# PSUM tile packing for the input transposes and the warm-up matmuls at the start of the first projection

A Trainium2 kernel in Tile, reviewed for correctness before it was run.

## The reference

~~~python
import math
import jax
import jax.numpy as jnp
from jax import lax
import numpy as np
D_MODEL = 2048
BATCH = 1
SEQ = 256
DEPTH = 1
DEC_BATCH = 8
DEC_SEQ = 1
PAST_LEN = 1024
PAGE_SIZE = 128
MEM_LEN = 256
CHUNK = 128
G_GROUPS = 8
G_WIDTH = 768
G_GDIM = G_WIDTH // G_GROUPS
SWA_HEADS = 12
SWA_KV = 4
SWA_HD = 64
SWA_WIDTH = SWA_HEADS * SWA_HD
SWA_KV_WIDTH = SWA_KV * SWA_HD
WINDOW = 128
QBLOCK = 128
MEM_HEADS = 4
MEM_HD = 128
MEM_WIDTH = MEM_HEADS * MEM_HD
N_BRANCH = 3
D_FF = 5632
CONV_W = 3
EPS = 1e-6
N_IN = 2 * G_WIDTH + SWA_WIDTH + 2 * SWA_KV_WIDTH + MEM_WIDTH + N_BRANCH * D_MODEL
kernel_name = 'hybrid_gmlp_swa_mem_convffn_step'
def rmsnorm(x, g):
    xf = x.astype(jnp.float32)
    y = xf * lax.rsqrt(jnp.mean(xf * xf, axis=-1, keepdims=True) + EPS)
    return (y * g.astype(jnp.float32)).astype(x.dtype)
def alibi_slopes(n):
    p = 2 ** int(math.floor(math.log2(n)))
    base = [2.0 ** (-8.0 * (i + 1) / p) for i in range(p)]
    extra = [2.0 ** (-8.0 * (2 * i + 1) / (2 * p)) for i in range(n - p)]
    return jnp.asarray(base + extra, dtype=jnp.float32)
def gmlp_spatial(v, ws, bs):
    B, T, _ = v.shape
    L = min(CHUNK, T)
    nc = -(-T // L)
    tp = nc * L
    if tp > T:
        v = jnp.pad(v, ((0, 0), (0, tp - T), (0, 0)))
    vr = v.reshape(B, nc, L, G_GROUPS, G_GDIM)
    w = jnp.tril(ws[:, :L, :L])
    m = jnp.einsum('gts,bnsgc->bntgc', w, vr) + jnp.transpose(bs[:, :L])[None, None, :, :, None]
    return m.reshape(B, tp, G_WIDTH)[:, :T]
def swa_attention(q, k, v, prefix_k, prefix_v, start, sinks, slopes):
    B, T = q.shape[0], q.shape[1]
    G = SWA_HEADS // SWA_KV
    P = prefix_k.shape[1]
    if P < WINDOW:
        padw = ((0, 0), (WINDOW - P, 0), (0, 0), (0, 0))
        prefix_k = jnp.pad(prefix_k, padw)
        prefix_v = jnp.pad(prefix_v, padw)
    kcat = jnp.concatenate([prefix_k.astype(k.dtype), k], axis=1)
    vcat = jnp.concatenate([prefix_v.astype(v.dtype), v], axis=1)
    new_k_buf = kcat[:, T:]
    new_v_buf = vcat[:, T:]
    qb = min(QBLOCK, T)
    nb = -(-T // qb)
    tp = nb * qb
    if tp > T:
        q = jnp.pad(q, ((0, 0), (0, tp - T), (0, 0), (0, 0)))
        kcat = jnp.pad(kcat, ((0, 0), (0, tp - T), (0, 0), (0, 0)))
        vcat = jnp.pad(vcat, ((0, 0), (0, tp - T), (0, 0), (0, 0)))
    kw = WINDOW + qb
    idx = jnp.arange(nb)[:, None] * qb + jnp.arange(kw)[None, :]
    kb = kcat[:, idx]
    vb = vcat[:, idx]
    qr = q.reshape(B, nb, qb, SWA_KV, G, SWA_HD)
    s = jnp.einsum('bnqkgd,bnskd->bnkgqs', qr, kb).astype(jnp.float32) * (SWA_HD ** -0.5)
    qpos = start + jnp.arange(tp).reshape(nb, qb)
    kpos = start - WINDOW + idx
    dist = qpos[:, :, None] - kpos[:, None, :]
    valid = (dist >= 0) & (dist <= WINDOW) & (kpos[:, None, :] >= 0)
    bias = -slopes.reshape(SWA_KV, G)[None, :, :, None, None] * dist[:, None, None].astype(jnp.float32)
    s = jnp.where(valid[:, None, None], s + bias, -jnp.inf)
    sink = jnp.broadcast_to(sinks.astype(jnp.float32).reshape(1, 1, SWA_KV, G, 1, 1), s.shape[:-1] + (1,))
    p = jax.nn.softmax(jnp.concatenate([s, sink], axis=-1), axis=-1)[..., :-1]
    o = jnp.einsum('bnkgqs,bnskd->bnqkgd', p.astype(vb.dtype), vb)
    return o.reshape(B, tp, SWA_WIDTH)[:, :T], new_k_buf, new_v_buf
def memory_attention(q, mk, mv):
    B, T = q.shape[0], q.shape[1]
    s = jnp.einsum('bthd,bmhd->bhtm', q, mk.astype(q.dtype)).astype(jnp.float32) * (MEM_HD ** -0.5)
    p = jax.nn.softmax(s, axis=-1).astype(q.dtype)
    return jnp.einsum('bhtm,bmhd->bthd', p, mv.astype(q.dtype)).reshape(B, T, MEM_WIDTH)
def layer_forward(x, start, swa_pk, swa_pv, mem_k, mem_v, conv_prefix, slopes,
                  norm_mix_g, w_in, gmlp_norm_g, gmlp_ws, gmlp_bs, attn_sinks,
                  w_br_g, w_br_a, w_br_m, w_out, norm_ffn_g, w_up, conv_w, conv_b, w_down):
    B, T, _ = x.shape
    xn = rmsnorm(x, norm_mix_g)
    z = xn @ w_in
    c1 = G_WIDTH
    c2 = c1 + G_WIDTH
    c3 = c2 + SWA_WIDTH
    c4 = c3 + SWA_KV_WIDTH
    c5 = c4 + SWA_KV_WIDTH
    c6 = c5 + MEM_WIDTH
    zu, zv, zq, zk, zvv, zm, zg = jnp.split(z, [c1, c2, c3, c4, c5, c6], axis=-1)
    u = jax.nn.gelu(zu)
    vg = rmsnorm(jax.nn.gelu(zv), gmlp_norm_g)
    o_g = u * gmlp_spatial(vg, gmlp_ws, gmlp_bs)
    c0 = ((start + T - 1) // CHUNK) * CHUNK - start
    v_rows = vg[:, c0:]
    q = zq.reshape(B, T, SWA_HEADS, SWA_HD)
    k = zk.reshape(B, T, SWA_KV, SWA_HD)
    v = zvv.reshape(B, T, SWA_KV, SWA_HD)
    o_a, kbuf, vbuf = swa_attention(q, k, v, swa_pk, swa_pv, start, attn_sinks, slopes)
    o_m = memory_attention(zm.reshape(B, T, MEM_HEADS, MEM_HD), mem_k, mem_v)
    gates = jax.nn.sigmoid(zg.astype(jnp.float32)).astype(x.dtype).reshape(B, T, N_BRANCH, D_MODEL)
    merged = (gates[:, :, 0] * (o_g @ w_br_g) + gates[:, :, 1] * (o_a @ w_br_a)
              + gates[:, :, 2] * (o_m @ w_br_m))
    x = x + merged @ w_out
    h = rmsnorm(x, norm_ffn_g) @ w_up
    hc = jnp.concatenate([conv_prefix.astype(h.dtype), h], axis=1)
    hconv = conv_b
    for j in range(CONV_W):
        hconv = hconv + hc[:, j:j + T] * conv_w[j]
    a, b = jnp.split(hconv, 2, axis=-1)
    x = x + (jax.nn.gelu(a) * b) @ w_down
    conv_buf = hc[:, -(CONV_W - 1):]
    return x, kbuf, vbuf, v_rows, conv_buf
def setup_inputs(seed: int = 0) -> dict:
    key = jax.random.key(seed)
    ks = jax.random.split(key, 32)
    def nrm(k, shape, scale):
        return jax.random.normal(k, shape, jnp.float32) * scale
    win_buf = min(WINDOW, PAST_LEN)
    return {
        'x_prompt': nrm(ks[0], (BATCH, SEQ, D_MODEL), 1.0),
        'x_sample': nrm(ks[1], (DEC_BATCH, DEC_SEQ, D_MODEL), 1.0),
        'cache_swa_k': nrm(ks[2], (DEPTH, DEC_BATCH, win_buf, SWA_KV, SWA_HD), 1.0),
        'cache_swa_v': nrm(ks[3], (DEPTH, DEC_BATCH, win_buf, SWA_KV, SWA_HD), 1.0),
        'cache_mem_k': nrm(ks[4], (DEPTH, DEC_BATCH, MEM_LEN, MEM_HEADS, MEM_HD), 1.0),
        'cache_mem_v': nrm(ks[5], (DEPTH, DEC_BATCH, MEM_LEN, MEM_HEADS, MEM_HD), 1.0),
        'state_conv': nrm(ks[6], (DEPTH, DEC_BATCH, CONV_W - 1, 2 * D_FF), 1.0),
        'mem_prompt': nrm(ks[7], (BATCH, MEM_LEN, D_MODEL), 1.0),
        'norm_mix_g': 1.0 + nrm(ks[8], (DEPTH, D_MODEL), 0.02),
        'w_in': nrm(ks[9], (DEPTH, D_MODEL, N_IN), D_MODEL ** -0.5),
        'gmlp_norm_g': 1.0 + nrm(ks[10], (DEPTH, G_WIDTH), 0.02),
        'gmlp_ws': nrm(ks[11], (DEPTH, G_GROUPS, CHUNK, CHUNK), 0.5 * CHUNK ** -0.5),
        'gmlp_bs': 1.0 + nrm(ks[12], (DEPTH, G_GROUPS, CHUNK), 0.02),
        'attn_sinks': nrm(ks[13], (DEPTH, SWA_HEADS), 0.5),
        'mem_norm_g': 1.0 + nrm(ks[14], (DEPTH, D_MODEL), 0.02),
        'w_mem_kv': nrm(ks[15], (DEPTH, D_MODEL, 2 * MEM_WIDTH), D_MODEL ** -0.5),
        'w_br_g': nrm(ks[16], (DEPTH, G_WIDTH, D_MODEL), G_WIDTH ** -0.5),
        'w_br_a': nrm(ks[17], (DEPTH, SWA_WIDTH, D_MODEL), SWA_WIDTH ** -0.5),
        'w_br_m': nrm(ks[18], (DEPTH, MEM_WIDTH, D_MODEL), MEM_WIDTH ** -0.5),
        'w_out': nrm(ks[19], (DEPTH, D_MODEL, D_MODEL), D_MODEL ** -0.5),
        'norm_ffn_g': 1.0 + nrm(ks[20], (DEPTH, D_MODEL), 0.02),
        'w_up': nrm(ks[21], (DEPTH, D_MODEL, 2 * D_FF), D_MODEL ** -0.5),
        'conv_w': nrm(ks[22], (DEPTH, CONV_W, 2 * D_FF), CONV_W ** -0.5),
        'conv_b': nrm(ks[23], (DEPTH, 2 * D_FF), 0.02),
        'w_down': nrm(ks[24], (DEPTH, D_FF, D_MODEL), D_FF ** -0.5),
        'final_norm_g': 1.0 + nrm(ks[25], (D_MODEL,), 0.02),
    }
def reference(x_prompt, x_sample, cache_swa_k, cache_swa_v, cache_mem_k, cache_mem_v, state_conv,
              mem_prompt, norm_mix_g, w_in, gmlp_norm_g, gmlp_ws, gmlp_bs, attn_sinks, mem_norm_g,
              w_mem_kv, w_br_g, w_br_a, w_br_m, w_out, norm_ffn_g, w_up, conv_w, conv_b, w_down,
              final_norm_g):
    slopes = alibi_slopes(SWA_HEADS)
    xp = x_prompt
    xs = x_sample
    Bp = xp.shape[0]
    pk, pv, sk, sv, mkp, mvp, gvp, gvs, cvp, cvs = ([] for _ in range(10))
    zero_kv = jnp.zeros((Bp, 0, SWA_KV, SWA_HD), xp.dtype)
    zero_conv = jnp.zeros((Bp, CONV_W - 1, 2 * D_FF), xp.dtype)
    for l in range(DEPTH):
        lw = dict(norm_mix_g=norm_mix_g[l], w_in=w_in[l], gmlp_norm_g=gmlp_norm_g[l],
                  gmlp_ws=gmlp_ws[l], gmlp_bs=gmlp_bs[l], attn_sinks=attn_sinks[l],
                  w_br_g=w_br_g[l], w_br_a=w_br_a[l], w_br_m=w_br_m[l], w_out=w_out[l],
                  norm_ffn_g=norm_ffn_g[l], w_up=w_up[l], conv_w=conv_w[l], conv_b=conv_b[l],
                  w_down=w_down[l])
        mkv = rmsnorm(mem_prompt, mem_norm_g[l]) @ w_mem_kv[l]
        mk = mkv[..., :MEM_WIDTH].reshape(Bp, MEM_LEN, MEM_HEADS, MEM_HD)
        mv = mkv[..., MEM_WIDTH:].reshape(Bp, MEM_LEN, MEM_HEADS, MEM_HD)
        xp, kb, vb, gv, cb = layer_forward(xp, 0, zero_kv, zero_kv, mk, mv, zero_conv, slopes, **lw)
        pk.append(kb); pv.append(vb); mkp.append(mk); mvp.append(mv); gvp.append(gv); cvp.append(cb)
        xs, kb, vb, gv, cb = layer_forward(xs, PAST_LEN, cache_swa_k[l], cache_swa_v[l], cache_mem_k[l],
                                           cache_mem_v[l], state_conv[l], slopes, **lw)
        sk.append(kb); sv.append(vb); gvs.append(gv); cvs.append(cb)
    y_prompt = rmsnorm(xp, final_norm_g)
    y_sample = rmsnorm(xs, final_norm_g)
    return (y_prompt, y_sample, jnp.stack(pk), jnp.stack(pv), jnp.stack(sk), jnp.stack(sv),
            jnp.stack(mkp), jnp.stack(mvp), jnp.stack(gvp), jnp.stack(gvs), jnp.stack(cvp), jnp.stack(cvs))
_drawn_inputs = setup_inputs
def setup_inputs(seed=0):
    import zlib
    import numpy as np
    out = dict(_drawn_inputs(seed))
    spreads = {}
    factors = {'norm_mix_g': 2.766,
     'gmlp_norm_g': 21.27,
     'gmlp_bs': 21.907,
     'attn_sinks': 49.456,
     'mem_norm_g': 21.352,
     'norm_ffn_g': 8.039,
     'conv_b': 10.993,
     'final_norm_g': 20.107,
     'cache_mem_k': 5.028,
     'cache_mem_v': 4.705}
    for name, (base, spread) in spreads.items():
        noise = np.random.default_rng([zlib.crc32(name.encode()), seed]).standard_normal(out[name].shape)
        drawn = base * np.exp(spread * noise) if base else spread * noise
        out[name] = jnp.asarray(drawn.astype(out[name].dtype))
    for name, factor in factors.items():
        out[name] = (out[name] * factor).astype(out[name].dtype)
    return out
~~~

## The kernel before

This version deadlocked:

~~~text
DeadlockException: Deadlock detected!
Tile xtp_173 (needed by I-174, InstMatmult from kernel.py::37) is waiting for a slot of tag 'mis' of pool 'psM' (bufs=4); all of that tag's slots are held by xstp_121, xtp_124, xtp_125, xtp_170.
Tile raw_355 (needed by I-356, InstDMACopy from kernel.py::37) is waiting for a slot of tag 'raw' (without tag= or offset=, a tile's tag is its name) of pool 'wp' (bufs=4); all of that tag's slots are held by raw_202, raw_213, raw_261, raw_308.
If the tiles on a line above must be live at the same time, raise bufs= for their tag or give some of them another tag.
  line 1291, in kernel: with tile.TileContext(nc) as tc:
~~~

Parts that the change does not touch are left out, as marked.

~~~python
import math
from contextlib import ExitStack
import concourse.bass as bass
import concourse.tile as tile
from concourse import mybir
from concourse.masks import make_identity
from concourse._compat import with_exitstack
F32 = mybir.dt.float32
F32R = mybir.dt.float32r
BF16 = mybir.dt.bfloat16
AF = mybir.ActivationFunctionType
ALU = mybir.AluOpType
AX = mybir.AxisListType
PSUM = bass.MemoryType.PSUM
D = 2048
NP = 256
NS = 8
NT = NP + NS
KB = D // 128
FF = 5632
FB = FF // 128
EPS = 1e-6
QS = 64 ** -0.5
MS = 128 ** -0.5
# ... lines 25 to 29 left out
SLOPES = alibi()
class InOrder:
    def __init__(self, tc, eng):
        self.tc, self.eng, self.prev = tc, eng, None
    def __getattr__(self, name):
        f = getattr(self.eng, name)
        def call(*a, **k):
            r = f(*a, **k)
            if self.prev is not None:
                self.tc.add_manual_dep(r.ins, self.prev.ins.name,
                                       mybir.DependencyInfo(mybir.DependencyClass.NoSync,
                                                            mybir.DependencyReason.DATA), reason="order")
            self.prev = r
            return r
        return call
@with_exitstack
def body(ctx, tc, x_prompt, x_sample, cache_swa_k, cache_swa_v, cache_mem_k, cache_mem_v, state_conv,
         mem_prompt, norm_mix_g, w_in, gmlp_norm_g, gmlp_ws, gmlp_bs, attn_sinks, mem_norm_g, w_mem_kv,
         w_br_g, w_br_a, w_br_m, w_out, norm_ffn_g, w_up, conv_w, conv_b, w_down, final_norm_g,
         slope_col,
         y_prompt, y_sample, o_kp, o_vp, o_ks, o_vs, o_mk, o_mv, o_gp, o_gs, o_cp, o_cs):
    nc = tc.nc
    V, S, T, Y, G = (InOrder(tc, e) for e in (nc.vector, nc.scalar, nc.tensor, nc.sync, nc.gpsimd))
    add_, mul_, sub_ = ALU.add, ALU.mult, ALU.subtract
    cst = ctx.enter_context(tc.tile_pool(name="cst", bufs=1))
    res = ctx.enter_context(tc.tile_pool(name="res", bufs=1))
    wp = ctx.enter_context(tc.tile_pool(name="wp", bufs=3))
    sm = ctx.enter_context(tc.tile_pool(name="sm", bufs=4))
    psA = ctx.enter_context(tc.tile_pool(name="psA", bufs=4, space=PSUM))
    psM = ctx.enter_context(tc.tile_pool(name="psM", bufs=4, space=PSUM))
    def acc_t(name="acc"):
        return psA.tile([128, 512], F32, name=name, tag="acc")
    def mis_t(name="mis"):
        return psM.tile([128, 512], F32, name=name, tag="mis")
    TL = {}
    clock = [0]
    def at(slot, fn):
        assert slot > clock[0], (slot, clock[0])
        TL.setdefault(slot, []).append(fn)
    def later(n, fn):
        at(clock[0] + n, fn)
    def pump():
        clock[0] += 1
        for fn in TL.pop(clock[0], ()):
            fn()
    def drain():
        while TL:
            pump()
    def inv_sqrt(dst, v, shape):
        y = sm.tile(shape, F32, name="rs_y", tag="rs_y%d" % shape[1], bufs=2)
        t = sm.tile(shape, F32, name="rs_t", tag="rs_t%d" % shape[1], bufs=2)
        def a():
            S.activation(y, v, AF.Sqrt)
        def b():
            V.reciprocal(y, y)
            V.scalar_tensor_tensor(out=t, in0=y, scalar=-0.5, in1=y, op0=mul_, op1=mul_)
            V.tensor_tensor(t, t, v, op=mul_)
            V.scalar_tensor_tensor(out=dst, in0=t, scalar=1.5, in1=y, op0=add_, op1=mul_)
        return a, b
    def token_norm(src, dst):
        st = {}
        def a():
            tp = st["tp"] = mis_t("ntp")
            T.matmul(tp[:, :NT], lhsT=ones, rhs=src, start=True, stop=True)
        def b():
            v = st["v"] = sm.tile([128, NT], F32, name="nvb", tag="sq", bufs=4)
            V.tensor_scalar(v, st["tp"][:, :NT], 1.0 / D, EPS, op0=mul_, op1=add_)
            S.activation(dst, v, AF.Sqrt)
        def c():
            y = st["y"] = sm.tile([128, NT], F32, name="nyb", tag="sq", bufs=4)
            V.reciprocal(y, dst)
        def d():
            v, y = st["v"], st["y"]
            V.scalar_tensor_tensor(out=dst, in0=y, scalar=-0.5, in1=y, op0=mul_, op1=mul_)
            V.tensor_tensor(v, dst, v, op=mul_)
            V.scalar_tensor_tensor(out=dst, in0=v, scalar=1.5, in1=y, op0=add_, op1=mul_)
        return a, b, c, d
    st_ld = ExitStack()
    ld = st_ld.enter_context(tc.tile_pool(name="ld", bufs=1, side="right"))
    xls = [ld.tile([128, 2, 256], F32, name="xl%d" % i) for i in range(8)]
    xs = ld.tile([128, 128], F32, name="xs")
    gm = ld.tile([128, 128], F32, name="gm")
    grow = ld.tile([48, 128], F32, name="grow")
    ones = cst.tile([128, 128], F32, name="ones")
    G.memset(ones, 1.0)
    G.memset(gm, 0.0)
    S.dma_start(xs, x_sample.rearrange("b o (k f) -> (b o k) f", f=128))
    S.dma_start(gm[0:16, :], norm_mix_g[0].rearrange("(k p) -> k p", p=128))
    ident = cst.tile([128, 128], F32, name="ident")
    make_identity(nc, ident)
    warm = cst.tile([128, 1], F32, name="warm")
    S.activation(warm, ones[:, 0:1], AF.Sqrt)
    xT = res.tile([128, KB, NT], F32, name="xT")
    xhi = res.tile([128, KB, NT], F32R, name="xhi", tag="xhi")
    xlo = res.tile([128, KB, NT], F32R, name="xlo", tag="xlo")
    gT = cst.tile([128, 64], F32, name="gT")
    cvT = cst.tile([128, 4, 88], F32, name="cvT")
    r_bc = cst.tile([128, NT], F32, name="r_bc")
    r2_bc = cst.tile([128, NT], F32, name="r2_bc")
    P8 = cst.tile([128, 88, 8], F32, name="P8")
    ssum = cst.tile([128, NT], F32, name="ssum")
    ST = cst.tile([128, 2, 32], F32, name="ST")
    pTs = cst.tile([128, 2, 32], F32, name="pTs")
    ssm = cst.tile([128, 2, 8], F32, name="ssm")
    rmm = cst.tile([128, 2], F32, name="rmm")
    R, M, held = {}, {}, {}
    st_mix, st_pb, st_me, st_gt, st_s2, st_s2p, st_s3k, st_s3v, st_s1, st_s5, st_mg = (
        ExitStack() for _ in range(11))
    NP_ = slice(0, NP)
    NS_ = slice(NP, NT)
    def x_load(i):
        Y.dma_start(xls[i], x_prompt[0, :, 256 * i:256 * i + 256].rearrange("(t p) f -> p t f", p=128))
        if i == 7:
            for j, g in enumerate((mem_norm_g[0], norm_ffn_g[0], final_norm_g)):
                Y.dma_start(grow[16 * j:16 * j + 16, :], g.rearrange("(k p) -> k p", p=128))
    def x_first():
        tg, tx = mis_t("gtp"), mis_t("xstp")
        T.transpose(out=tx[:, 0:128], in_=xs, identity=ident)
        T.transpose(out=tg[:, 0:128], in_=gm, identity=ident)
        tps = [mis_t("xtp")[:, NP_] for _ in range(2)]
        for j in range(2):
            for t in range(2):
                T.transpose(out=tps[j][:, 128 * t:128 * t + 128], in_=xls[0][:, t, 128 * j:128 * j + 128], identity=ident)
        rows = tx[:, 0:128].rearrange("p (b k) -> p k b", k=KB)
        gx = sm.tile([128, KB, NS], F32, name="gx", bufs=1)
        V.tensor_copy(gT[:, 0:16], tg[:, 0:16])
        V.tensor_tensor(gx, rows, gT[:, 0:16].unsqueeze(2).to_broadcast([128, KB, NS]), op=mul_)
        S.activation(xhi[:, 0, NP_], tps[0], AF.Copy, scale=gT[:, 0:1])
        S.copy(xhi[:, :, NS_], gx)
        V.tensor_scalar(xhi[:, 1, NP_], tps[1], gT[:, 1:2], None, op0=mul_)
        V.scalar_tensor_tensor(out=xlo[:, 0, NP_], in0=tps[0], scalar=gT[:, 0:1], in1=xhi[:, 0, NP_],
                               op0=mul_, op1=sub_)
        V.tensor_tensor(xlo[:, :, NS_], gx, xhi[:, :, NS_], op=sub_)
        def second():
            V.scalar_tensor_tensor(out=xlo[:, 1, NP_], in0=tps[1], scalar=gT[:, 1:2], in1=xhi[:, 1, NP_],
                                   op0=mul_, op1=sub_)
        def kept():
            x_kept(0, tps)
            V.tensor_copy(xT[:, :, NS_], rows)
            G.tensor_tensor(gx, xT[:, :, NS_], xT[:, :, NS_], op=mul_)
            later(4, lambda: V.reduce_sum(ssum[:, NS_], gx.rearrange("p k b -> p b k"), axis=AX.X))
        return second, kept
    def x_parts(k0):
        xl = xls[k0 // 2]
        tps = []
        for j in range(2):
            tp = mis_t("xtp")
            js = slice(128 * j, 128 * j + 128)
            for t in range(2):
                T.transpose(out=tp[:, 128 * t:128 * t + 128], in_=xl[:, t, js], identity=ident)
            tps.append(tp[:, NP_])
        for j in range(2):
            S.activation(xhi[:, k0 + j, NP_], tps[j], AF.Copy, scale=gT[:, k0 + j:k0 + j + 1])
        for j in range(2):
            V.scalar_tensor_tensor(out=xlo[:, k0 + j, NP_], in0=tps[j], scalar=gT[:, k0 + j:k0 + j + 1],
                                   in1=xhi[:, k0 + j, NP_], op0=mul_, op1=sub_)
        return tps
    def x_kept(k0, tps):
        S.copy(xT[:, k0, NP_], tps[0])
        V.tensor_copy(xT[:, k0 + 1, NP_], tps[1])
        sq = [sm.tile([128, NT], F32, name="sq", tag="sq", bufs=4)[:, NP_] if k0 + j else ssum[:, NP_]
              for j in range(2)]
        S.activation(sq[0], tps[0], AF.Square)
        if k0 < KB - 2:
            G.tensor_tensor(sq[1], xT[:, k0 + 1, NP_], xT[:, k0 + 1, NP_], op=mul_)
        else:
            S.activation(sq[1], tps[1], AF.Square)
        E = G if k0 < KB - 2 else V
        if k0:
            E.tensor_tensor(ssum[:, NP_], ssum[:, NP_], sq[0], op=add_)
        E.tensor_tensor(ssum[:, NP_], ssum[:, NP_], sq[1], op=add_)
    def x_pair(k0):
        if k0 < KB:
            x_kept(k0, x_parts(k0))
    def gains():
        tp = mis_t("gtp")
        T.transpose(out=tp[:, 0:48], in_=grow, identity=ident[:48, :48])
        V.tensor_copy(gT[:, 16:64], tp[:, 0:48])
    items = []
    def act(fn):
        items.append((None, fn))
    def split(load, n, pairs, between=None):
        raw = wp.tile([128, 2, 512], F32, name="raw", tag="raw", bufs=4)
        load(raw)
        his = [wp.tile([128, 512], F32R, name="whi", tag="whi", bufs=6) for _ in range(2)]
        los = [wp.tile([128, 512], F32R, name="wlo", tag="wlo", bufs=6) for _ in range(2)]
        vs = []
        for j in range(2):
            v = (raw[:, j, :n], his[j][:, :n], los[j][:, :n])
            if pairs:
                v = (v[0].rearrange("p (h i d) -> p h i d", h=2, i=3),) + tuple(
                    x.rearrange("p (i h d) -> p h i d", h=2, i=3) for x in v[1:])
            vs.append(v)
        for r, h, l in vs:
            S.copy(h, r)
        for r, h, l in vs:
            V.tensor_tensor(l, r, h, op=sub_)
            if between and r is vs[0][0]:
                between()
        return list(zip(his, los))
    def run():
        chunks = [i for i, it in enumerate(items) if it[0]]
        ws, nxt, pos = {}, 0, 0
        for i, (sp, fn) in enumerate(items):
            if sp is None:
                fn()
                continue
            look = pos + (0 if pos == 0 else 1 if pos < 4 else 2)
            while nxt < len(chunks) and nxt <= look:
                if nxt == 0:
                    x_load(0)
                    wake = mis_t("wake")
                    for _ in range(6):
                        T.matmul(wake[:, 0:128], lhsT=ones, rhs=ones, start=True, stop=True)
                    second, held["x"] = x_first()
                    for _ in range(5):
                        T.matmul(wake[:, 0:128], lhsT=ones, rhs=ones, start=True, stop=True)
                    ws[chunks[0]] = split(*items[chunks[0]][0], between=second)
                else:
                    ws[chunks[nxt]] = split(*items[chunks[nxt]][0])
                nxt += 1
                if nxt < 8:
                    x_load(nxt)
            fn(ws.pop(i))
            pos += 1
    def blk(t, m):
        return t[:, 128 * m:128 * m + 128]
    def gemm(load, nkb, nm, ab, evac, pairs=False, pre=None, mid=None, banks=None, lead=False):
        st = {}
        def chunk(kc):
            def mm(ws):
                if pre:
                    pre(kc)
                if kc == 0:
                    st["acc"] = banks() if banks else [acc_t() for _ in range(nm)]
                ahi, alo = ab()
                def three(m, j):
                    o, kb = st["acc"][m][:, :NT], 2 * kc + j
                    hi, lo = blk(ws[j][0], m), blk(ws[j][1], m)
                    T.matmul(o, lhsT=hi, rhs=ahi[:, kb, :], start=kb == 0, stop=False)
                    T.matmul(o, lhsT=hi, rhs=alo[:, kb, :], start=False, stop=False)
                    T.matmul(o, lhsT=lo, rhs=ahi[:, kb, :], start=False, stop=kb == nkb - 1)
                early = lead and kc == 0
                if early:
                    for m in range(nm):
                        three(m, 0)
                for m in range(nm):
                    o = st["acc"][m][:, :NT]
                    for j in range(early, 2):
                        three(m, j)
                    if kc == nkb // 2 - 1:
                        evac(m, o)
                    if mid and m == 0:
                        mid(kc)
                    pump()
            return mm
        for kc in range(nkb // 2):
            items.append(((lambda raw, kc=kc: load(raw, kc), 128 * nm, pairs), chunk(kc)))
    def wload(w, c0, n, r0=0):
        def load(raw, kc):
            a = r0 + 256 * kc
            Y.dma_start(raw[:, :, :n], w[a:a + 256, c0:c0 + n].rearrange("(j p) n -> p j n", p=128))
        return load
    def r_evac(name, b0, f=None):
        def evac(m, ps):
            if f is None:
                V.tensor_tensor(R[name][:, b0 + m, :], ps, r_bc, op=mul_)
            else:
                V.scalar_tensor_tensor(out=R[name][:, b0 + m, :], in0=ps, scalar=f, in1=r_bc, op0=mul_, op1=mul_)
        return evac
    win = w_in[0]
    def xab():
        return xhi, xlo
    def f6(name, dt=F32):
        R[name] = R["mix"].tile([128, 6, NT], dt, name=name, tag="f6", bufs=5)
        return R[name]
    def f4(name, dt=F32):
        R[name] = R["mix"].tile([128, 4, NT], dt, name=name, tag="f4", bufs=3)
        return R[name]
    def mid_q0(kc):
        x_pair(2 * kc + 2)
        if kc == 0:
            held.pop("x")()
    def open_mix():
        st_ld.close()
        R["mix"] = st_mix.enter_context(tc.tile_pool(name="mix", bufs=1))
        pb = st_pb.enter_context(tc.tile_pool(name="pb", bufs=1))
        R["kvT"] = pb.tile([128, 4, NT], F32, name="kvT")
        R["mkT"] = pb.tile([128, 4, 256], F32, name="mkT")
        R["mv_tm"] = pb.tile([128, 2, 512], F32, name="mv_tm")
        f6("qT")
        for m in range(3):
            r_evac("qT", 0, QS)(m, held[m])
    def x_norm():
        for f, n in zip(token_norm(ssum, r_bc), (1, 2, 4, 6)):
            later(n, f)
        later(9, gains)
        later(10, open_mix)
    gemm(wload(win, 1536, 384), KB, 3, xab, held.__setitem__, pairs=True, mid=mid_q0, lead=True)
    act(x_norm)
    gemm(wload(win, 1536 + 384, 384), KB, 3, xab, r_evac("qT", 3, QS), pairs=True,
         banks=lambda: [acc_t(), mis_t("acc_"), mis_t("acc_")])
    gemm(wload(win, 2304, 512), KB, 4, xab, r_evac("kvT", 0))
    act(lambda: plan())
    def mem_load(i):
        if i < 4:
            ml = M["ml", i] = R["me"].tile([128, 2, 512], F32, name="ml", tag="ml", bufs=2)
            Y.dma_start(ml, mem_prompt[0, :, 512 * i:512 * i + 512].rearrange("(t p) f -> p t f", p=128))
    def mem_prep(kc):
        me = R["me"]
        ml = M["ml", kc // 2][:, :, 256 * (kc % 2):256 * (kc % 2) + 256]
        tp = mis_t("mtp")
        for j in range(2):
            for tb in range(2):
                c = 256 * j + 128 * tb
                T.transpose(out=tp[:, c:c + 128], in_=ml[:, tb, 128 * j:128 * j + 128], identity=ident)
        mhi = me.tile([128, 2, 256], F32R, name="mhi", bufs=2)
        mlo = me.tile([128, 2, 256], F32R, name="mlo", bufs=2)
        g = [gT[:, 16 + 2 * kc + j:17 + 2 * kc + j] for j in range(2)]
        for j in range(2):
            S.activation(mhi[:, j, :], tp[:, 256 * j:256 * j + 256], AF.Copy, scale=g[j])
        for j in range(2):
            V.scalar_tensor_tensor(out=mlo[:, j, :], in0=tp[:, 256 * j:256 * j + 256], scalar=g[j], in1=mhi[:, j, :],
                                   op0=mul_, op1=sub_)
        junk = me.tile([128, 256], BF16, name="junk", bufs=1)
        for tb in range(2):
            S.activation(junk, ml[:, tb, :], AF.Square, accum_out=ssm[:, tb, kc:kc + 1])
# ... lines 357 to 359 left out
    def pre_m(kc):
        if kc == 0:
            f4("qmT")
            R["me"] = st_me.enter_context(tc.tile_pool(name="me", bufs=1, side="right"))
# ... lines 364 to 368 left out
    def mem_norm():
        vm = sm.tile([128, 2], F32, name="vm", bufs=1)
# ... lines 371 to 377 left out
    def mem_out(c):
        for tb in range(2):
            tr = slice(128 * tb, 128 * tb + 128)
            a = M["acc"][2 * c + tb]
            if c == 0:
                t = M["mk", tb] = R["me"].tile([128, 512], F32, name="mk", tag="ml", bufs=2)
# ... lines 384 to 394 left out
    def mk_trans(tb):
        tp = mis_t("mktp")
        mk = M["mk", tb]
        for h in range(4):
            T.transpose(out=tp[:, 128 * h:128 * h + 128], in_=mk[:, 128 * h:128 * h + 128], identity=ident)
        later(2, lambda: S.copy(R["mkT"][:, :, 128 * tb:128 * tb + 128], tp.rearrange("p (h t) -> p h t", h=4)))
    def mem_chunk(kc, c):
        def mm(ws):
            if kc == 0 and c == 0:
                M["acc"] = [acc_t("macc") for _ in range(4)]
            if c == 0 and kc < 7:
                mem_prep(kc + 1)
# ... lines 407 to 422 left out
    for kc in range(8):
        for c in range(2):
            items.append(((lambda raw, kc=kc, c=c: wload(w_mem_kv[0], 512 * c, 512)(raw, kc), 512, False),
                          mem_chunk(kc, c)))
    def after_mem():
# ... lines 428 to 451 left out
    def conv_plan(p, b):
        sv = state_conv[0].rearrange("b r (n q i) -> q (b r) n i", q=4, i=32)
        st = {}
        def opening():
            s5 = st["p"] = st_s5.enter_context(tc.tile_pool(name="s5", bufs=1))
            st["crow"] = []
            for c in range(4):
                crow = s5.tile([88, 128], F32, name="crow", bufs=4)
                Y.dma_start(crow, (conv_w[0, c] if c < 3 else conv_b[0]).rearrange("(k p) -> k p", p=128))
                st["crow"].append(crow)
            for c in range(2):
                load(c)
        def load(c):
            si = st["si", c] = st["p"].tile([128, 22, 32], F32, name="si", bufs=2)
# ... lines 466 to 468 left out
        def taps_(i):
            tp = mis_t("ctp")
            T.transpose(out=tp[:, 0:88], in_=st["crow"][i], identity=ident[:88, :88])
            later(1, lambda: V.tensor_copy(cvT[:, i, :], tp[:, 0:88]))
        def rows(c, k):
            ns = slice(22 * c + 11 * k, 22 * c + 11 * k + 11)
            so = st["p"].tile([128, 11, 32], F32, name="so", bufs=2)
# ... lines 476 to 478 left out
            t1 = st["p"].tile([128, 11, 8], F32, name="t1", bufs=2)
# ... lines 480 to 495 left out
    def swa_plan(p, b):
        st, A, B = {}, {}, {}
        def opening():
            s2 = st["c"] = st_s2.enter_context(tc.tile_pool(name="s2", bufs=1))
            sp = st["p"] = st_s2p.enter_context(tc.tile_pool(name="s2p", bufs=1))
            Dm = st["Dm"] = sp.tile([128, 384], F32, name="Dm")
# ... lines 502 to 510 left out
            for n, sh in (("sinkb", [128, 12]), ("sinkc", [128, 1]), ("slc", [128, 1]), ("vv_tm", [128, 2, 256]),
                          ("k_tm", [128, 256]), ("ks_tm", [8, 512])):
                st[n] = s2.tile(sh, F32, name=n)
# ... lines 514 to 518 left out
        def kv_tokens():
            kvT = R["kvT"]
            tp, tp2 = mis_t("vtp"), mis_t("ktp")
            for tb in range(2):
                for q in range(2):
                    c = 128 * (2 * tb + q)
                    T.transpose(out=tp[:, c:c + 128], in_=kvT[:, 2 + q, 128 * tb:128 * tb + 128], identity=ident)
            for q in range(2):
                T.transpose(out=tp2[:, 128 * q:128 * q + 128], in_=kvT[:, q, 128:256], identity=ident)
            def cp():
                S.copy(st["vv_tm"], tp.rearrange("p (a b) -> p a b", a=2))
                S.copy(st["k_tm"], tp2[:, 0:256])
            later(1, cp)
        def kv_tokens_s():
            tp = mis_t("kstp")
            for c in range(4):
                T.transpose(out=tp[:8, 128 * c:128 * c + 128], in_=R["kvT"][:, c, 256:264], identity=ident)
            later(2, lambda: V.tensor_copy(st["ks_tm"], tp[:8, :]))
        def kv_store():
# ... lines 538 to 554 left out
        def biased(t):
            q, half, i = heads[t]
            h = 6 * q + 3 * half + i
            s = A["s", t] = st["p"].tile([128, 384], F32, name="s", bufs=3)
            V.scalar_tensor_tensor(out=s, in0=st["Dm"], scalar=-SLOPES[h], in1=A.pop(("ps", t))[:, 0:384],
                                   op0=mul_, op1=add_)
            nm = A["nm", t] = sm.tile([128, 2], F32, name="nm")
# ... lines 562 to 564 left out
        def expd(t):
# ... lines 566 to 568 left out
            es = A["es", t] = sm.tile([128, 2], F32, name="es")
            den = A["den", t] = sm.tile([128, 2], F32, name="den")
# ... lines 571 to 579 left out
        def trans(t):
            tp = A["tp", t] = mis_t("ptp")
            s = A.pop(("s", t))
            for a in range(3):
                T.transpose(out=tp[:, 128 * a:128 * a + 128], in_=s[:, 128 * a:128 * a + 128], identity=ident)
        def copied(t):
            w = A["pT", t] = st["p"].tile([128, 384], F32, name="pT", bufs=2)
# ... lines 587 to 615 left out
        def s_opening():
            st_s2p.close()
            ss = st["s"] = st_s2p.enter_context(tc.tile_pool(name="s2s", bufs=1))
            Ds = st["Ds"] = ss.tile([128, 129], F32, name="Ds")
            G.iota(Ds, pattern=[[-1, 129]], base=128, channel_multiplier=0, allow_small_or_imprecise_dtypes=True)
            QZ = st["QZ"] = ss.tile([128, 2, 8, 32], F32, name="QZ")
            G.memset(QZ, 0.0)
            st["nv"] = ss.tile([128, 2, 8, 6], F32, name="nv")
# ... lines 624 to 630 left out
        def load(n, src, b):
            t = B[n, b] = st["s"].tile([128, 256], F32, name=n, tag="kc", bufs=8)
            Y.dma_start(t, src[0, b].rearrange("w h d -> w (h d)"))
        def ktrans(b):
            kt = B.pop(("k", b))
            tp = B["tp", b] = mis_t("kctp")
            for q in range(2):
                T.transpose(out=tp[:, 128 * q:128 * q + 128], in_=kt[:, 128 * q:128 * q + 128], identity=ident)
        def kcopy(b):
            KT = B["KT", b] = st["s"].tile([128, 2, 129], F32, name="KT", bufs=2)
# ... lines 641 to 649 left out
        def s_bias(k):
            sS = B["sS", k] = st["s"].tile([128, 129], F32, name="sS", tag="sS", bufs=2)
            V.scalar_tensor_tensor(out=sS, in0=st["Ds"], scalar=st["slc"], in1=B["ps"][:, 0:129], op0=mul_, op1=add_)
            nm = B["nm", k] = sm.tile([128, 1], F32, name="nm1")
            V.reduce_max(nm, sS, axis=AX.X)
            V.tensor_scalar(nm, nm, st["sinkc"], -1.0, op0=ALU.max, op1=mul_)
        def s_exp(k):
            sS, nm = B["sS", k], B["nm", k]
            es = B["es", k] = sm.tile([128, 1], F32, name="es1")
            den = B["den", k] = sm.tile([128, 1], F32, name="den1")
# ... lines 660 to 666 left out
        def s_trans(k):
            sS = B["sS", k]
            tp = B["stp"] = mis_t("sstp")
            T.transpose(out=tp[:, 0:128], in_=sS[:, 0:128], identity=ident)
            T.transpose(out=tp[0:1, 128:256], in_=sS[:, 128:129], identity=ident)
        def s_copy(k):
            tp = B["stp"]
            B["pT", k] = st["s"].tile([128, 128], F32, name="pTb", tag="pTb", bufs=2)
            B["pn", k] = st["s"].tile([1, 128], F32, name="pnb", tag="pnb", bufs=2)
# ... lines 676 to 728 left out
    def mem_plan(p):
        A, st = {}, {}
        q_dram = tc.dram_tile([8, 512], F32, name="q_dram")
        def k_opening():
            st["k"] = st_s3k.enter_context(tc.tile_pool(name="s3k", bufs=1, side="right"))
        def q_trans():
            tp = A["q"] = mis_t("qstp")
            for h in range(4):
                T.transpose(out=tp[:8, 128 * h:128 * h + 128], in_=R["qmT"][:, h, 256:264], identity=ident)
        def q_store():
            qs = st["k"].tile([8, 512], F32, name="qs")
            V.tensor_copy(qs, A.pop("q")[:8, :])
            G.dma_start(q_dram, qs)
        def k_load(u):
            b, jb = u // 2, u % 2
            if jb == 0:
                A["qb", b] = st["k"].tile([128, 512], F32, name="qb", bufs=2)
                Y.dma_start(A["qb", b], q_dram[b].partition_broadcast(128))
            A["k", u] = st["k"].tile([128, 512], F32, name="mkc", bufs=8)
# ... lines 748 to 753 left out
        def s_trans():
            st_s3k.close()
            R["gtp0"] = st_gt.enter_context(tc.tile_pool(name="gtp0", bufs=3, side="right"))
            st["v"] = st_s3v.enter_context(tc.tile_pool(name="s3v", bufs=1))
            tp = A["st"] = mis_t("sttp")
            for jb in range(2):
                T.transpose(out=tp[:32, 128 * jb:128 * jb + 128], in_=ST[:, jb, :], identity=ident)
        def s_max():
            nm = A["nm"] = sm.tile([32, 1], F32, name="nm3", bufs=1)
            V.reduce_max(nm, A["st"][:32, 0:256], axis=AX.X)
            V.tensor_scalar(nm, nm, -1.0, None, op0=mul_)
        def s_exp():
            den = A["den"] = sm.tile([32, 1], F32, name="den3", bufs=1)
            pS = A["pS"] = st["v"].tile([32, 256], F32, name="pS")
# ... lines 768 to 771 left out
        def s_back():
            tp = A["st2"] = mis_t("stt2")
            for jb in range(2):
                T.transpose(out=tp[:, 32 * jb:32 * jb + 32], in_=A["pS"][:, 128 * jb:128 * jb + 128],
                            identity=ident[:32, :32])
        def s_copy():
            V.tensor_copy(pTs, A.pop("st2")[:, 0:64].rearrange("p (a b) -> p a b", a=2))
            zf = st["v"].tile([128, 135], F32, name="zf")
# ... lines 780 to 782 left out
        def unit_rows():
            A["ez"] = st["v"].tile([128, 135], F32R, name="ez")
            V.tensor_copy(A["ez"], A["zf"])
        def v_load(u):
            b, jb = u // 2, u % 2
            A["v", u] = st["v"].tile([128, 512], F32, name="mvc", bufs=8)
# ... lines 789 to 795 left out
        def v_hi(b):
            A["vh", b] = st["v"].tile([128, 512], F32R, name="vhi", bufs=2)
            S.copy(A["vh", b], A["v", 2 * b])
        def v_lo(b):
            A["vl", b] = st["v"].tile([128, 512], F32R, name="vlo", bufs=2)
# ... lines 801 to 807 left out
        def o_copy():
            A["os"] = st["v"].tile([8, 512], F32, name="os_", tag="p_", bufs=2)
            V.tensor_copy(A["os"], A.pop("ov")[:8, :])
        def o_trans():
            tp = A["ot"] = mis_t("ostp")
            for h in range(4):
                T.transpose(out=tp[:, 8 * h:8 * h + 8], in_=A["os"][:, 128 * h:128 * h + 128], identity=ident[:8, :8])
        def o_out(lo):
            o = A["ot"][:, 0:32].rearrange("p (h b) -> p h b", h=4)
# ... lines 817 to 825 left out
        def maxed(h):
            nm = A["nm", h] = sm.tile([128, 2], F32, name="nm2", bufs=2)
            V.reduce_max(nm, A["ps", h].rearrange("p (a b) -> p a b", a=2), axis=AX.X)
            V.tensor_scalar(nm, nm, -1.0, None, op0=mul_)
        def expd(h):
            p_ = A["p", h] = st["v"].tile([128, 2, 256], F32, name="p_", tag="p_", bufs=2)
            den = A["d", h] = sm.tile([128, 2], F32, name="den2", bufs=2)
# ... lines 833 to 841 left out
        def trans(h):
            tp, p_ = mis_t("mptp"), A.pop(("p", h))
            A["tp", h] = tp
            for jb in range(2):
                for tb in range(2):
                    c = 256 * jb + 128 * tb
                    T.transpose(out=tp[:, c:c + 128], in_=p_[:, tb, 128 * jb:128 * jb + 128], identity=ident)
        def copied(h):
            A["pT", h] = st["v"].tile([128, 2, 256], F32, name="mpT", bufs=2)
# ... lines 851 to 887 left out
    def gmlp_plan(p, b):
# ... lines 889 to 892 left out
        def opening():
            s1 = st["p"] = st_s1.enter_context(tc.tile_pool(name="s1", bufs=1))
            for n, sh in (("gbc", [128, 768]), ("bsr", [8, 128]), ("w00", [8, 8]), ("b00", [8, 8]),
                          ("wT", [128, 8, 128]), ("bsT", [128, 8]), ("vg", [128, 2, 768]), ("vs", [8, 768]),
                          ("ss", [128, 3]), ("rv", [128, 3])):
                st[n] = s1.tile(sh, F32, name=n)
            for c in range(2):
                st["wr", c] = s1.tile([128, 4, 128], F32, name="wr%d" % c)
# ... lines 901 to 912 left out
        def w_trans(c):
            tp = A["w", c] = mis_t("wtp")
            for g in range(4):
                T.transpose(out=tp[:, 128 * g:128 * g + 128], in_=st["wr", c][:, g, :], identity=ident)
        def w_copy(c):
            S.copy(st["wT"][:, 4 * c:4 * c + 4, :], A.pop(("w", c)).rearrange("p (g t) -> p g t", g=4))
        def b_trans():
            tp = A["b"] = mis_t("bstp")
            T.transpose(out=tp[:, 0:8], in_=st["bsr"], identity=ident[:8, :8])
        def b_copy():
            V.tensor_copy(st["bsT"], A.pop("b")[:, 0:8])
        def rows(tb):
            return (128, st["vg"][:, tb, :]) if tb < 2 else (8, st["vs"])
        def v_trans(tb, i):
            n, _ = rows(tb)
            tp = A["v", tb, i] = mis_t("vgtp")
            for k in range(4 - 2 * i):
                T.transpose(out=tp[:n, 128 * k:128 * k + 128], in_=R["vT"][:, 4 * i + k, 128 * tb:128 * tb + n],
                            identity=ident)
        def v_copy(tb, i):
            n, d = rows(tb)
            c = 512 - 256 * i
            V.tensor_copy(d[:, 512 * i:512 * i + c], A.pop(("v", tb, i))[:n, 0:c])
        def v_sq(tb):
            n, d = rows(tb)
            j = st["p"].tile([128, 768], BF16, name="gj")
# ... lines 939 to 962 left out
        def m_trans(bp):
            tp = A["t", bp] = mis_t("mtp_")
            for k in range(2):
                for tb in range(2):
                    f = 128 * (2 * bp + k)
                    T.transpose(out=tp[:, 256 * k + 128 * tb:256 * k + 128 * tb + 128], in_=st["vg"][:, tb, f:f + 128],
                                identity=ident)
        def m_mul(bp):
            u = R["uT"][:, 2 * bp:2 * bp + 2, 0:256]
# ... lines 972 to 976 left out
        def s_trans():
            tp = A["s"] = mis_t("astp")
            for k in range(6):
                T.transpose(out=tp[:, 8 * k:8 * k + 8], in_=st["vs"][:, 128 * k:128 * k + 128], identity=ident[:8, :8])
        def s_mul():
            V.tensor_tensor(R["uT"][:, :, 256:264], A.pop("s")[:, 0:48].rearrange("p (b t) -> p b t", b=6),
# ... lines 983 to 1024 left out
    def gates(gi):
        for br in range(3):
            def pre(kc, br=br):
                if kc == 0:
                    R["gt", gi, br] = R["gtp%d" % (gi % 2)].tile([128, 4, NT], F32, name="gt", tag="gt")
# ... lines 1030 to 1043 left out
    def open_gt():
        R["gtp1"] = st_gt.enter_context(tc.tile_pool(name="gtp1", bufs=3, side="right"))
    def open_merge():
        drain()
        st_pb.close()
        mg = st_mg.enter_context(tc.tile_pool(name="mg", bufs=1))
        R["m"] = (mg.tile([128, KB, NT], F32R, name="mghi"), mg.tile([128, KB, NT], F32R, name="mglo"))
# ... lines 1051 to 1074 left out
    def square(kb):
# ... lines 1076 to 1078 left out
        sq = sm.tile([128, NT], F32, name="sq", tag="sq", bufs=4)
        S.activation(sq, xT[:, kb, :], AF.Square)
        return sq
    def open_xg():
        R["xg"] = (res.tile([128, KB, NT], F32R, name="xg_hi", tag="xhi"),
                   res.tile([128, KB, NT], F32R, name="xg_lo", tag="xlo"))
    act(open_xg)
    def out_evac(gi):
        def evac(m, ps):
            kb = 4 * gi + m
            x = xT[:, kb, :]
            hi, lo = (t[:, kb, :] for t in R["xg"])
            g = gT[:, 32 + kb:33 + kb]
            V.tensor_tensor(x, ps, x, op=add_)
            def one():
# ... lines 1094 to 1102 left out
    def open_ff():
# ... lines 1104 to 1109 left out
        ff = R["ff"] = ctx.enter_context(tc.tile_pool(name="ff", bufs=1))
        R["a"] = (ff.tile([128, 24, NT], F32R, name="ahi"), ff.tile([128, 24, NT], F32R, name="alo"))
        R["C"] = [ff.tile([128, 4, 32], F32, name="C%d" % i) for i in range(2)]
        R["CT"] = ff.tile([128, 88, 32], F32, name="CT")
# ... lines 1114 to 1146 left out
    def conv_group(gq, half):
        f0 = 4 * gq if half == 0 else 24 + 4 * gq
        st = {}
        for ab in range(2):
            n0 = f0 + FB * ab
            def pre(kc, ab=ab):
                if kc == 0:
                    st["H", ab] = R["ff"].tile([128, 4, NT + 2], F32, name="H", bufs=2)
                    G.memset(st["H", ab][:, :, 0:2], 0.0)
                    st[ab] = R["ff"].tile([128, 4, NT], F32, name="t", bufs=3)
# ... lines 1157 to 1168 left out
    def down(gi, half, nk):
        def pre(kc):
            if kc == 0 and half == 1 and gi == 0:
                R["y"] = (res.tile([128, 2, D], F32, name="y_tm", tag="xhi"),
                          res.tile([8, D], F32, name="ys_tm", tag="xlo"))
# ... lines 1174 to 1179 left out
            if kc == 0 and half == 1:
                R["yg"] = R["ff"].tile([128, 4, NT], F32, name="yg", bufs=2)
        def evac(m, ps):
# ... lines 1183 to 1185 left out
            if half == 0:
                return
            yg, g = R["yg"], gT[:, 48 + kb:49 + kb]
            def one():
                sq = square(kb)
                if gi == 3 and m > 1:
                    last_sq.append(sq)
                elif kb:
                    later(2, lambda: G.tensor_tensor(ssum, ssum, sq, op=add_))
# ... lines 1195 to 1207 left out
    def y_trans(gi, yg, tb):
        np_ = 128 if tb < 2 else 8
        tp = mis_t("ytp")
        for m in range(4):
            T.transpose(out=tp[:np_, 128 * m:128 * m + 128], in_=yg[:, m, 128 * tb:128 * tb + np_], identity=ident)
        c = slice(512 * gi, 512 * gi + 512)
        dst = R["y"][0][:, tb, c] if tb < 2 else R["y"][1][:, c]
# ... lines 1215 to 1220 left out
    def y_block(m):
        for tb in range(3):
            np_ = 128 if tb < 2 else 8
            T.transpose(out=R["yt"][tb][:np_, 128 * m:128 * m + 128], in_=R["yg"][:, m, 128 * tb:128 * tb + np_],
                        identity=ident)
    for half in range(2):
        nk = 24 if half == 0 else 20
# ... lines 1228 to 1233 left out
    y_tm, ys_tm = R["y"]
    nts = [acc_t("nt") for _ in range(3)]
    def sums(q, start, stop):
        for tb in range(3):
# ... lines 1238 to 1244 left out
    nv = sm.tile([128, 3], F32, name="nv_", tag="nv_", bufs=2)
    ry = sm.tile([128, 3], F32, name="ry", bufs=1)
# ... lines 1247 to 1265 left out
_INS = ['x_prompt', 'x_sample', 'cache_swa_k', 'cache_swa_v', 'cache_mem_k', 'cache_mem_v', 'state_conv',
# ... lines 1267 to 1269 left out
_OUTS = [(1, 256, 2048), (8, 1, 2048), (1, 1, 128, 4, 64), (1, 1, 128, 4, 64), (1, 8, 128, 4, 64),
         (1, 8, 128, 4, 64), (1, 1, 256, 4, 128), (1, 1, 256, 4, 128), (1, 1, 128, 768), (1, 8, 1, 768),
         (1, 1, 2, 11264), (1, 8, 2, 11264)]
def kernel(**inputs):
# ... lines 1274 to 1278 left out
    def add(name, a):
        arrays[f"in_{name}_dram"] = a
        args.append(nc.dram_tensor(f"in_{name}_dram", a.shape, mybir.dt.from_np(a.dtype), kind="ExternalInput").ap())
# ... lines 1282 to 1288 left out
    for i, shape in enumerate(_OUTS):
        args.append(nc.dram_tensor(f"out_{i}_dram", shape, F32, kind="ExternalOutput").ap())
# ... lines 1291 to 1295 left out
~~~

## The change

The start of the kernel is to need fewer PSUM slots of tag `mis`, so that the transposes of the next pair of input blocks can start while the first pair is still kept for later use. Each pair of 128-column x blocks now shares one bank as two 256-column halves. The transposed gain rows share a bank with the transposed sample rows, and the warm-up matmuls move to a spare `acc` bank.

~~~diff
--- before.py
+++ after.py
@@ -142,18 +142,19 @@
         if i == 7:
             for j, g in enumerate((mem_norm_g[0], norm_ffn_g[0], final_norm_g)):
                 Y.dma_start(grow[16 * j:16 * j + 16, :], g.rearrange("(k p) -> k p", p=128))
     def x_first():
-        tg, tx = mis_t("gtp"), mis_t("xstp")
+        tx = mis_t("xstp")
         T.transpose(out=tx[:, 0:128], in_=xs, identity=ident)
-        T.transpose(out=tg[:, 0:128], in_=gm, identity=ident)
-        tps = [mis_t("xtp")[:, NP_] for _ in range(2)]
+        T.transpose(out=tx[:, 128:256], in_=gm, identity=ident)
+        tp = mis_t("xtp")
+        tps = [tp[:, 256 * j:256 * j + 256] for j in range(2)]
         for j in range(2):
             for t in range(2):
                 T.transpose(out=tps[j][:, 128 * t:128 * t + 128], in_=xls[0][:, t, 128 * j:128 * j + 128], identity=ident)
         rows = tx[:, 0:128].rearrange("p (b k) -> p k b", k=KB)
         gx = sm.tile([128, KB, NS], F32, name="gx", bufs=1)
-        V.tensor_copy(gT[:, 0:16], tg[:, 0:16])
+        V.tensor_copy(gT[:, 0:16], tx[:, 128:144])
         V.tensor_tensor(gx, rows, gT[:, 0:16].unsqueeze(2).to_broadcast([128, KB, NS]), op=mul_)
         S.activation(xhi[:, 0, NP_], tps[0], AF.Copy, scale=gT[:, 0:1])
         S.copy(xhi[:, :, NS_], gx)
         V.tensor_scalar(xhi[:, 1, NP_], tps[1], gT[:, 1:2], None, op0=mul_)
@@ -170,15 +171,14 @@
             later(4, lambda: V.reduce_sum(ssum[:, NS_], gx.rearrange("p k b -> p b k"), axis=AX.X))
         return second, kept
     def x_parts(k0):
         xl = xls[k0 // 2]
-        tps = []
+        tp = mis_t("xtp")
+        tps = [tp[:, 256 * j:256 * j + 256] for j in range(2)]
         for j in range(2):
-            tp = mis_t("xtp")
             js = slice(128 * j, 128 * j + 128)
             for t in range(2):
-                T.transpose(out=tp[:, 128 * t:128 * t + 128], in_=xl[:, t, js], identity=ident)
-            tps.append(tp[:, NP_])
+                T.transpose(out=tps[j][:, 128 * t:128 * t + 128], in_=xl[:, t, js], identity=ident)
         for j in range(2):
             S.activation(xhi[:, k0 + j, NP_], tps[j], AF.Copy, scale=gT[:, k0 + j:k0 + j + 1])
         for j in range(2):
             V.scalar_tensor_tensor(out=xlo[:, k0 + j, NP_], in0=tps[j], scalar=gT[:, k0 + j:k0 + j + 1],
@@ -237,9 +237,9 @@
             look = pos + (0 if pos == 0 else 1 if pos < 4 else 2)
             while nxt < len(chunks) and nxt <= look:
                 if nxt == 0:
                     x_load(0)
-                    wake = mis_t("wake")
+                    wake = acc_t("wake")
                     for _ in range(6):
                         T.matmul(wake[:, 0:128], lhsT=ones, rhs=ones, start=True, stop=True)
                     second, held["x"] = x_first()
                     for _ in range(5):
~~~

## The check

The check is the build for the chip, then a run in the instruction-level simulator with its race detector on. The run must end, and the outputs must be finite and agree with the reference within bounds. The ways it can end:

A. it passes
B. a data race: two accesses to the same memory (SBUF, PSUM or DRAM) that nothing orders, a PSUM bank conflict among them
C. a semaphore race: a wait that different increments can meet, or an increment or clear that is not ordered with a wait and can change what the wait sees
D. deadlock or hang: instructions wait on each other for ever, whether the build finds the cycle, the simulator stops, or the run times out
E. NaN or inf turns up in an output or on the way
F. wrong values: finite, but they differ from the reference by more than the check allows
G. a read of memory that was never written or still holds another tile's data, or an access out of bounds
H. the build refuses the kernel: no space, an operand or instruction that the hardware rules do not allow, or a check of the builder such as low-precision accumulation
I. the chip stops the program with an error

## The review, before the run

**Slots of tag `mis` (4).** `x_first` now holds `xstp` and one `xtp`, both live until `kept()` runs in `mid_q0(0)`. `x_pair(2)` runs before that and takes a third. After `kept()`, each `x_parts` needs one. The second projection takes two as `acc_`, leaving two for `ntp` and `gtp`. Peak demand fits, so the reported cycle is gone.

**Slots of tag `acc` (4).** `wake` takes one and its last matmul precedes the GEMM. The first projection holds three until `open_mix`. The second projection's single `acc_t()` takes the slot that `wake` left. This fits.

**Weights.** `raw` has 4 slots and is freed by the split. `whi` and `wlo` have 6 each, which is three chunks. At `pos` 4, chunks 4, 5 and 6 are live and chunk 3's matmuls are already emitted. No cycle there; the old `raw_355` wait was a consequence of the `mis` one.

**Packing.** `tx[:, 128:144]` holds the 16 gain columns, since `gm` rows 0 to 15 become columns. `tps[j]` covers columns 0 to 255 and 256 to 511, exactly one 2 KiB bank. The fp32 transposes do not accumulate, so a shared bank loses nothing. `mem_prep` already packs four transposes this way.

**Bank conflicts.** ScalarE and VectorE now read halves of one bank in `x_first` and `x_parts`. Tile orders same-bank pairs within a tensor, so this costs time only.

**GEMM inputs.** Chunk 0 needs `xhi` and `xlo` blocks 0 and 1. `second` writes `xlo[:, 1, NP_]` during the split, before `three(m, 1)`. Blocks 2 and 3 come from `mid_q0(0)`, before chunk 1. Sample columns are written for all 16 blocks at once.

**Least trusted: the sum of squares in `ssum`.** It has no memset. In `x_kept` the only initialising write to its prompt columns is at `k0 = 0`, where `sq[0]` is `ssum[:, NP_]` and `S.activation(sq[0], tps[0], AF.Square)` fills it. Every other `k0` runs `E.tensor_tensor(ssum[:, NP_], ssum[:, NP_], sq[0], op=add_)`.

`mid_q0(0)` reads:
- `x_pair(2 * kc + 2)`, which is `x_kept(2, ...)`;
- then `held.pop("x")()`, which is `kept()` and so `x_kept(0, tps)`.

So `x_kept(2)` comes first. Its GpSimd add reads 256 columns of `ssum` that nothing has written. Tile keeps program order on the tile, so nothing moves the `Square` ahead. `ssum` lies in the outermost pool `cst`, so its bytes were never another tile's; the simulator holds NaN there and the add produces NaN.

`x_kept(0)` then overwrites `ssum[:, NP_]` with block 0's squares. The NaN vanishes, but so do the squares of blocks 2 and 3. If the run were allowed to go on, 14 of 16 blocks would be summed. The mean square would be about 7/8 of the true value, and `r_bc` about 7% too large on all 256 prompt tokens, which is a finite error.

The deadlock at build hid this order in the earlier version, and the change does not touch `mid_q0`. The fix is to call `kept()` before `x_kept(2)`, or to memset `ssum` and always accumulate.

**Others.** `ssum[:, NS_]` is written by the delayed `reduce_sum` at tick 4, well before `token_norm` at tick 25. `gx` is used by one caller only. A slot cycle further on could have been masked by the early one, but nothing shown points to it.

The remaining doubt is how the failure is reported: as the unwritten read, as the NaN it yields, or as a final mismatch.

A 5%, B 2%, C 1%, D 9%, E 28%, F 13%, G 39%, H 2%, I 1%.

Forecast: G

## The result

The version read memory that it had not written, or went out of bounds.

~~~text
RuntimeError: Attempt to read data for sbuf tensor ssum_107 (id: 28) accessed memory that's uninitialized
~~~

## The repair

A later version passed the same check. Against the failing version:

~~~diff
--- before.py
+++ after.py
@@ -301,21 +301,24 @@
     def xab():
         return xhi, xlo
     def f6(name, dt=F32):
         R[name] = R["mix"].tile([128, 6, NT], dt, name=name, tag="f6", bufs=5)
         return R[name]
     def f4(name, dt=F32):
         R[name] = R["mix"].tile([128, 4, NT], dt, name=name, tag="f4", bufs=3)
         return R[name]
     def mid_q0(kc):
-        x_pair(2 * kc + 2)
         if kc == 0:
+            tps = x_parts(2)
             held.pop("x")()
+            x_kept(2, tps)
+        else:
+            x_pair(2 * kc + 2)
     def open_mix():
         st_ld.close()
         R["mix"] = st_mix.enter_context(tc.tile_pool(name="mix", bufs=1))
         pb = st_pb.enter_context(tc.tile_pool(name="pb", bufs=1))
         R["kvT"] = pb.tile([128, 4, NT], F32, name="kvT")
         R["mkT"] = pb.tile([128, 4, 256], F32, name="mkT")
         R["mv_tm"] = pb.tile([128, 2, 512], F32, name="mv_tm")
         f6("qT")
         for m in range(3):
~~~

## Why

`ssum` is the running sum of squares over the 16 blocks of x. It is allocated once by `ssum = cst.tile([128, NT], F32, name="ssum")` and is not set to zero before the sum starts. The code relies on block 0 to initialise the prompt columns.

In `x_kept`, the choice `if k0 + j else ssum[:, NP_]` makes `sq[0]` be `ssum[:, NP_]` only for `k0 = 0`. There `S.activation(sq[0], tps[0], AF.Square)` fills it without reading it. Every other pair takes the branch `if k0:` and runs `E.tensor_tensor(ssum[:, NP_], ssum[:, NP_], sq[0], op=add_)`, which reads the old sum.

`mid_q0(0)` called the two in the wrong order. Its first line, `x_pair(2 * kc + 2)`, is `x_pair(2)`, and so `x_kept(2, ...)`. Only afterwards did `held.pop("x")()` run `kept()`, and so `x_kept(0, tps)`. No earlier call reaches `x_kept`: `x_first` defines `kept` and hands it back without calling it.

The first access to the prompt columns of `ssum` was therefore a GpSimd read of 256 columns that nothing had written. The initialising `Square` came later in the code on the same bytes, so it had to wait for that read. The simulator stopped with "accessed memory that's uninitialized", naming `ssum_107`.

The change under review did not create this order; it only let the build finish. In the earlier version the order is the same, and it fits the deadlock too. The tiles named `xtp` come in code order as two from `x_first` (124 and 125), then two from `x_parts(2)` (170 and 173). Three holders came from `x_first` and one from `x_parts(2)`. The waiter 173 came next in code. The readers in `kept()` that would release the first three came later still, in order behind the work on 173.

The repair touches `mid_q0` only. For `kc == 0` it splits `x_pair(2)` into its halves. `tps = x_parts(2)` stays first and touches no part of `ssum`. `held.pop("x")()` then runs `x_kept(0)`, whose `Square` initialises the sum, and `x_kept(2, tps)` adds to it.

This is a cure. The first write now precedes the first read, and all 16 blocks are summed. The `else` branch is the old behaviour for the other trips. Keeping `x_parts(2)` ahead has nothing to do with the fault. By count it holds three `mis` slots at once, out of four.

A memset of `ssum` alone would have silenced the message and kept an error. Block 0's `Square` would still have overwritten the squares of blocks 2 and 3 (not run).

The message names the tensor, not the instruction; the line is read from the code, and a repair that changes only this order supports it. Whether simply calling `kept()` before `x_pair(2)` would also pass is not shown.

## On a chip

By the code, yes (not run): the add would take whatever bytes lay in `ssum`, and block 0's `Square` would then overwrite the result. The stale bytes would vanish, but so would the squares of blocks 2 and 3. Only 14 of 16 blocks would be summed, so if the blocks have similar size the norm factor of the prompt tokens would come out about 7% too large, finite and with no error.

## The review in hindsight

The review was right in letter and cause. The deciding step was to ask which call initialises `ssum[:, NP_]`. It found that only `k0 = 0` does, and then read the two lines of `mid_q0` in order: "So `x_kept(2)` comes first." It did this in a function that the change does not touch, having seen that the deadlock had hidden the order in the earlier version. Its first proposed fix, `kept()` before `x_kept(2)`, is the order the repair uses.

One step was loose. It wrote that "the simulator holds NaN there and the add produces NaN", and gave E 28%. The run refused the read itself, so no NaN from the add was ever reported. Its slot paragraph noted that `x_pair(2)` runs before `kept()`, but it did not say that the old deadlock and the unwritten read share that order. The same two lines of `mid_q0`, together with the slot count of the earlier version, account for the deadlock: the readers that would free `x_first`'s tiles were placed behind `x_parts(2)`.

## What to carry to other kernels

When an accumulator is initialised by its first contribution instead of a memset, find the call that makes the initialising write and check that it comes first in code order, above all where that call is deferred through a closure. After a deadlock is lifted, review the code behind it as if it were new, since the deadlocked version never executed it. Do not answer an uninitialised read on an accumulator with a memset before checking whether a later overwrite would still drop what was summed.
